# A change to a kernel

A Trainium2 kernel in Tile. Each change is traced through the code before it is run; then its result is given, and at the end why.

## The inputs

From the reference program:

~~~python
D_MODEL = 1024
BATCH = 1
SEQ = 512
DEPTH = 2
GRID_W = 64
CTX_LEN = 256
EXPAND = 2
D_INNER = EXPAND * D_MODEL
HG_HEAD_DIM = 128
HG_HEADS = D_INNER // HG_HEAD_DIM
HG_STREAMS = 5
FT_GROUPS = 8
FT_GROUP_DIM = D_INNER // FT_GROUPS
CHUNK = 64
N_MIXERS = 2
N_HGRN = (DEPTH + 1) // 2
N_FOURIER = DEPTH // 2
EPS = 1e-6
kernel_name = "hgrn2_fnet_interleaved_prefix_dit"
_drawn_inputs = setup_inputs
def setup_inputs(seed: int = 0) -> dict:
    key = jax.random.key(seed)
    ks = jax.random.split(key, 14)
    D, E = D_MODEL, D_INNER
    nrm = jax.random.normal
    return {
        'x': nrm(ks[0], (BATCH, SEQ, D), jnp.float32),
        'c': nrm(ks[1], (BATCH, D), jnp.float32),
        'ctx': nrm(ks[2], (BATCH, CTX_LEN, D), jnp.float32),
        'c_ctx': nrm(ks[3], (D,), jnp.float32),
        'ada_w': nrm(ks[4], (DEPTH, D, 3 * D), jnp.float32) * (0.5 * D ** -0.5),
        'ada_b': nrm(ks[5], (DEPTH, 3 * D), jnp.float32) * 0.01,
        'norm_g': 1.0 + 0.05 * nrm(ks[6], (DEPTH, D), jnp.float32),
        'hg_w_in': nrm(ks[7], (N_HGRN, D, HG_STREAMS * E), jnp.float32) * D ** -0.5,
        'hg_lb_logits': 0.5 * nrm(ks[8], (N_HGRN + 1, 2, E), jnp.float32),
        'hg_norm_g': 1.0 + 0.05 * nrm(ks[9], (N_HGRN, HG_HEAD_DIM), jnp.float32),
        'hg_w_out': nrm(ks[10], (N_HGRN, E, D), jnp.float32) * E ** -0.5,
        'ft_w_in': nrm(ks[11], (N_FOURIER, D, 2 * E), jnp.float32) * D ** -0.5,
        'ft_w_out': nrm(ks[12], (N_FOURIER, E, D), jnp.float32) * E ** -0.5,
        'final_g': 1.0 + 0.05 * nrm(ks[13], (D,), jnp.float32),
    }
def setup_inputs(seed=0):
    import zlib
    import numpy as np
    out = dict(_drawn_inputs(seed))
    spreads = {}
    factors = {'ctx': 8.0,
     'c_ctx': 8.0,
     'ada_b': 5.662,
     'norm_g': 3.503,
     'hg_lb_logits': 7.273,
     'hg_norm_g': 5.146}
    for name, (base, spread) in spreads.items():
        noise = np.random.default_rng([zlib.crc32(name.encode()), seed]).standard_normal(out[name].shape)
        drawn = base * np.exp(spread * noise) if base else spread * noise
        out[name] = __import__('jax').numpy.asarray(drawn.astype(out[name].dtype))
    for name, factor in factors.items():
        out[name] = (out[name] * factor).astype(out[name].dtype)
    return out
~~~

## The kernel

This version passes the check below. Parts that the changes do not touch are left out, as marked.

~~~python
from contextlib import ExitStack
import concourse.bass as bass
import concourse.tile as tile
from concourse import mybir
from concourse._compat import with_exitstack
F32 = mybir.dt.float32
F32R = mybir.dt.float32r
U8 = mybir.dt.uint8
AF = mybir.ActivationFunctionType
ALU = mybir.AluOpType
PSUM = bass.MemoryType.PSUM
P = 128
D = 1024
KT = D // P
T = 512
NT = T // P
TC = 256
NTC = TC // P
NH = 16
NG = 8
NF = 258
EPS = 1e-6
def view(t, off, dims):
    return bass.AP(t.tensor, t.offset + off, [t.ap[0]] + dims)
@with_exitstack
def hgrn_fourier_kernel(ctx: ExitStack, tc: tile.TileContext, a):
    nc = tc.nc
    v, s, g, pe = nc.vector, nc.scalar, nc.gpsimd, nc.tensor
    pc = ctx.enter_context(tc.tile_pool(name="pc", bufs=1))
    pw = ctx.enter_context(tc.tile_pool(name="pw", bufs=3))
    py = ctx.enter_context(tc.tile_pool(name="py", bufs=1))
    pd = ctx.enter_context(tc.tile_pool(name="pd", bufs=1, space=bass.MemoryType.DRAM))
    st_h = ExitStack()
    ph = st_h.enter_context(tc.tile_pool(name="ph", bufs=1))
    pp = ctx.enter_context(tc.tile_pool(name="pp", bufs=1, space=PSUM))
    def psum(tag, bufs, name):
        return pp.tile([P, 512], F32, tag=tag, name=name, bufs=bufs)
    def psP(name):
        return psum("P", 4, name)
    def psG(name):
        return psum("G", 2, name)
    def psM(name):
        return psum("M", 2, name)
    def split(hi, lo, src):
        s.activation(hi, src, AF.Copy)
        v.tensor_tensor(out=lo, in0=src, in1=hi.bitcast(F32), op=ALU.subtract)
    class Weights:
        def __init__(self, specs):
            self.specs, self.raw, self.parts = specs, [], []
        def loaded(self, n):
            while len(self.raw) <= min(n, len(self.specs) - 1):
                src, shape, _ = self.specs[len(self.raw)]
                j = len(self.raw)
                if src is None:
                    self.raw.append(None)
                    continue
                raw = pw.tile(shape, F32, tag="wr", name=f"wr{j}")
                nc.sync.dma_start(out=raw, in_=src)
                self.raw.append(raw)
        def halves(self, n):
            while len(self.parts) <= min(n, len(self.specs) - 1):
# ... lines 62 to 64 left out
                if j in pieces:
                    both = pw.tile([P, 2, KT // 2, P], F32R, tag="wh" if pieces[j] % 2 else "wl", name=f"wp{j}")
                    hi, lo = both[:, 0], both[:, 1]
                elif j == 3:
                    hi, lo = (p0.tile(shape, F32R, tag=f"junk{b}", name=f"wz{b}") for b in range(2))
                else:
                    hi = pw.tile(shape, F32R, tag="wh", name=f"wh{j}")
                    lo = pw.tile(shape, F32R, tag="wl", name=f"wl{j}")
                src = self.raw[j]
                if fold is not None:
                    src = fold(self, j)
                split(hi, lo, src)
                self.parts.append((hi, lo))
        def get(self, n):
            if n in pieces and pieces[n] < 5:
                self.halves(min(n + 4, n + 6 - pieces[n]))
            else:
                self.halves(n + 2 if n + 2 in pieces else n + 1)
            self.loaded(n + 3)
            return self.parts[n]
    def mm3(out, lh, ll, rh, rl, first, last):
        pe.matmul(out, lh, rh, start=first, stop=False)
        pe.matmul(out, lh, rl, start=False, stop=False)
        pe.matmul(out, ll, rh, start=False, stop=last)
    st_start = ExitStack()
    p0 = st_start.enter_context(tc.tile_pool(name="p0", bufs=1))
    ident = pc.tile([P, P], F32, name="ident")
    nc.sync.dma_start(out=ident, in_=a["ident"])
    vrow = p0.tile([P, P], F32, name="vrow")
    nc.sync.dma_start(out=vrow[:65, :], in_=a["vecs"])
    lrow = p0.tile([32, 2, P], F32, name="lrow")
    nc.sync.dma_start(out=lrow, in_=a["lbl"].rearrange("l r c -> r l c"))
    xs = p0.tile([P, NT + NTC, D], F32, name="xs")
    wa = {}
    def ada_load(d):
        wa[d] = []
        for j in range(2):
            h = KT // 2
            if d < 4:
                w = ph.tile([P, h, 256], F32, tag=f"t{2 * d + j}", name=f"wa{d}_{j}")
            else:
                w = p0.tile([P, h, 256], F32, name=f"wa{d}_{j}")
            nc.sync.dma_start(out=w, in_=a["ada_a"][d][:, j * h:(j + 1) * h, :])
            wa[d].append(w)
# ... lines 109 to 111 left out
    masks = pc.tile([P, 4, P], U8, name="masks")
    near_m = pc.tile([P, 32], U8, name="near_m")
    own_m = pc.tile([P, 32], F32, name="own_m")
    ones = pc.tile([P, 256], F32, name="ones")
    v.memset(ones, 1.0)
    ones_r = p0.tile([P, P], F32R, name="ones_r")
    v.tensor_copy(ones_r, ones[:, :P])
    nhalf = pc.tile([P, 8], F32, name="nhalf")
    g.memset(nhalf, -0.5)
    def keep_warm(n, name):
        wp = psG(name)
        for j in range(n):
            pe.matmul(wp, ones_r, view(ones_r, 0, [[0, 4], [1, P]]), start=True, stop=True)
# ... lines 125 to 127 left out
    vcol = pc.tile([P, 65], F32, name="vcol")
    v.tensor_copy(vcol, vp[:, :65])
    bp1 = pc.tile([P, 32], F32, name="bp1")
    v.tensor_scalar(out=bp1, in0=vcol[:, 16:48], scalar1=1.0, scalar2=None, op0=ALU.add)
    ngc = vcol[:, 64:65]
    lmx = p0.tile([32, P], F32, name="lmx")
    v.tensor_tensor(out=lmx, in0=lrow[:, 0, :], in1=lrow[:, 1, :], op=ALU.max)
    le = p0.tile([32, 2, P], F32, name="le")
    v.tensor_tensor(out=le, in0=lrow, in1=lmx.unsqueeze(1).broadcast_to([32, 2, P]), op=ALU.subtract)
    s.activation(le, le, AF.Exp)
    sgc = pc.tile([P, 16], F32, name="sgc")
    s.activation(sgc, vcol[:, 0:16], AF.Sigmoid)
    sel = p0.tile([P, 2], F32, name="sel")
# ... lines 141 to 143 left out
    scol = pc.tile([P, 2, KT], F32, name="scol")
    v.tensor_tensor(out=scol.rearrange("p a k -> p (a k)"), in0=vcol[:, 0:16], in1=sgc, op=ALU.mult)
    spad = p0.tile([P, KT, 32], F32, name="spad")
    g.memset(spad, 0.0)
    v.tensor_copy(spad[:, :, 0:2], scol.rearrange("p a k -> p k a"))
    v.tensor_tensor(out=lmx, in0=le[:, 0, :], in1=le[:, 1, :], op=ALU.add)
    v.reciprocal(lmx, lmx)
    v.tensor_tensor(out=lmx, in0=le[:, 0, :], in1=lmx, op=ALU.mult)
    lbc = pc.tile([P, 32], F32, name="lbc")
    omlb = pc.tile([P, 32], F32, name="omlb")
    def lower_bounds():
        lp = psM("lp")
        pe.transpose(lp[:, :32], lmx, ident[:32, :32])
        v.tensor_copy(lbc, lp[:, :32])
        v.tensor_scalar(out=omlb, in0=lbc, scalar1=-1.0, scalar2=1.0, op0=ALU.mult, op1=ALU.add)
    def rstd_of(ss, n, width, pool, name):
        r = pool.tile([P, n], F32, tag=f"rs{width}", name=f"rstd_{name}", bufs=4)
        g.tensor_scalar(out=r, in0=ss, scalar1=1.0 / width, scalar2=EPS, op0=ALU.mult, op1=ALU.add)
        g.tensor_tensor(out=r, in0=r, in1=nhalf[:, :n], op=ALU.pow)
        return r
    N = T + TC
    hlh = ph.tile([P, KT, N], F32R, name="hlh")
    hll = ph.tile([P, KT, N], F32R, name="hll")
    tiled = [t.rearrange("p k (n e c) -> p k e n c", e=2, c=P) for t in (hlh, hll)]
    mix = [None] * 4
    hlat = ([hlh[:, k, :T] for k in range(KT)], [hll[:, k, :T] for k in range(KT)])
    hctx = ([hlh[:, k, T:] for k in range(KT)], [hll[:, k, T:] for k in range(KT)])
    acol = pc.tile([P, KT, 2], F32, name="acol")
    bcol = pc.tile([P, KT, 2], F32, name="bcol")
    ss = p0.tile([P, NT + NTC], F32, name="ss")
    junk = [None, None]
    def square(n):
        if n < 2 or n == NT:
            for b in range(2):
                junk[b] = (p0 if n < NT else ph).tile([P, D], F32, tag=f"junk{b}" if n < NT else f"t{b}", name=f"junk{n}_{b}")
        if n % 2:
            v.scalar_tensor_tensor(out=junk[1], in0=xs[:, n, :], scalar=1.0, in1=xs[:, n, :], op0=ALU.mult, op1=ALU.mult,
                                   accum_out=ss[:, n:n + 1])
        else:
            s.activation(junk[0], xs[:, n, :], AF.Square, accum_out=ss[:, n:n + 1])
    def normalize(n):
        rst = rstd_of(ss[:, n:n + 1], 1, D, p0, f"x{n}")
        v.tensor_scalar(out=xs[:, n, :], in0=xs[:, n, :], scalar1=rst, scalar2=None, op0=ALU.mult)
    mcol = {}
    def ada_mm(d):
        rp = psM(f"rp{d}")
        for k in range(KT):
            j = 32 * (k % 4)
            pe.matmul(rp[j:j + 32, :256], spad[:, k, :], wa[d][k // 4][:, k % 4, :], start=(k < 4), stop=(k >= 4))
        row = p0.tile([P, 256], F32, tag="row", name=f"row{d}", bufs=2)
        s.activation(row, rp[:, :256], AF.Copy)
        mcol[d] = row
    def ada_cols(d):
        mp = psM(f"mp{d}")
        for h in range(2):
            pe.matmul(mp[:, h * 2:h * 2 + 2], mcol[d][:, h * P:(h + 1) * P], sel, start=True, stop=True)
        v.tensor_scalar(out=acol[:, d, :], in0=mp[:, 2:4], scalar1=bp1[:, 8 + d:9 + d],
                        scalar2=vcol[:, 48 + d:49 + d], op0=ALU.add, op1=ALU.mult)
        v.tensor_scalar(out=bcol[:, d, :], in0=mp[:, 0:2], scalar1=vcol[:, 16 + d:17 + d], scalar2=None, op0=ALU.add)
    turned = {}
    def turn(d, e):
        n0, n1 = ((0, NT), (NT, NT + NTC))[e]
        tp = turned[d, e] = psG(f"tp{d}_{e}")
        for n in range(n0, n1):
            pe.transpose(tp[:, (n - n0) * P:(n - n0 + 1) * P], xs[:, n, d * P:(d + 1) * P], ident)
    def modulate(d, e):
        n0, n1, th, tl = ((0, NT, *hlat), (NT, NT + NTC, *hctx))[e]
        w = (n1 - n0) * P
        tp = turned[d, e]
        s.activation(th[d], tp[:, :w], AF.Identity, scale=acol[:, d, e:e + 1], bias=bcol[:, d, e:e + 1])
        h32 = xs[:, n0:n1, d * P:(d + 1) * P]
        t3 = tp[:, :w].rearrange("p (n c) -> p n c", c=P)
        if e == 0 and d % 2:
            s.activation(h32, t3, AF.Identity, scale=acol[:, d, e:e + 1], bias=bcol[:, d, e:e + 1])
        else:
            v.tensor_scalar(out=h32, in0=t3, scalar1=acol[:, d, e:e + 1], scalar2=bcol[:, d, e:e + 1],
                            op0=ALU.mult, op1=ALU.add)
        v.tensor_tensor(out=tl[d].rearrange("p (n c) -> p n c", c=P), in0=h32,
                        in1=th[d].bitcast(F32).rearrange("p (n c) -> p n c", c=P), op=ALU.subtract)
    specs = []
    at = {}
    pieces = {}
    def spec(key, src, shape, fold=None):
        at[key] = len(specs)
        specs.append((src, shape, fold))
    def fold_piece(w, j):
        p = pieces[j]
        w.loaded(j - p + 1)
        f1, f2 = w.raw[j - p], w.raw[j - p + 1]
        a11, a12, a21, a22 = f1[:, :4], f1[:, 4:], f2[:, :4], f2[:, 4:]
        if p == 2:
            g.tensor_tensor(out=a21, in0=a21, in1=a22, op=ALU.add)
            g.tensor_tensor(out=a11, in0=a21, in1=a11, op=ALU.subtract)
        elif p == 4:
            g.tensor_tensor(out=a21, in0=a22, in1=a11, op=ALU.subtract)
        elif p == 5:
            g.tensor_tensor(out=a12, in0=a12, in1=a11, op=ALU.subtract)
        return (a11, a12, a11, a21, a21, a12, a22)[p]
    def head_specs(i):
        if i < 2:
            for st in (1, 2):
                spec(("w", i, st), a["hg_w"][i, st], [P, KT, P])
        else:
            for p in range(7):
                pieces[len(specs)] = p
                spec(("f", i, p), a["hg_w"][i, 1 + p] if p < 2 else None, [P, KT, P], fold_piece)
        for st in (0, 3):
            spec(("w", i, st), a["hg_w"][i, st], [P, KT, P])
    for pr in range(NH // 2):
        head_specs(2 * pr)
        for b in range(2):
            spec(("v", pr, b), a["hg_v"][pr, b], [P, 4, 256])
        head_specs(2 * pr + 1)
    for k in range(16):
        spec(("o0", 0, k), a["hg_wout"][k], [P, D])
    for k in range(13):
        spec(("o0", 1, k), a["hg_wout"][k], [P, D])
    def fold_sum(w, j):
        w.loaded(j + 1)
        eo = ph.tile([P, KT, P], F32, tag="hc11", name=f"eo{j}")
        v.tensor_tensor(out=eo, in0=w.raw[j], in1=w.raw[j + 1], op=ALU.add)
        return eo
    def fold_diff(w, j):
        eo = ph.tile([P, KT, P], F32, tag="hc11", name=f"eo{j}")
        v.tensor_tensor(out=eo, in0=w.raw[j - 1], in1=w.raw[j], op=ALU.subtract)
        return eo
    EARLY = 3
    zl = [(gr, sl) for gr in range(NG) for sl in range(2)]
    for j in range(EARLY):
        spec(("z",) + zl[j], a["ft_w"][zl[j][0], 2 + zl[j][1]], [P, KT, P])
    for gr in range(NG):
        spec(("u", gr, 0), a["ft_w"][gr, 0], [P, KT, P], fold_sum)
        spec(("u", gr, 1), a["ft_w"][gr, 1], [P, KT, P], fold_diff)
        for j in range(max(EARLY, 2 * gr + 2), min(16, 2 * gr + 4)):
            spec(("z",) + zl[j], a["ft_w"][zl[j][0], 2 + zl[j][1]], [P, KT, P])
    def fold_gate(w, j):
        v.tensor_tensor(out=w.raw[j], in0=w.raw[j], in1=gates[1], op=ALU.mult)
        return w.raw[j]
    for k in range(16):
        spec(("o1", k), a["ft_wout"][k], [P, D], fold_gate)
    W = Weights(specs)
    FIRST = (1, 2, 0, 3)
    with tc.manual_schedule(engines={mybir.EngineType.PE, mybir.EngineType.Activation, mybir.EngineType.DVE}):
        first = {}
        def product(j, k):
            st = FIRST[j]
            if k == 0:
                first[st] = psP(f"first{st}")
            mm3(first[st], W.parts[j][0][:, k, :], W.parts[j][1][:, k, :], hlat[0][k], hlat[1][k], k == 0, k == KT - 1)
        W.loaded(0)
        ada_load(1)
        ada_load(2)
        W.loaded(1)
        ada_load(3)
        ada_load(4)
        W.loaded(2)
        for d in range(5, KT):
            ada_load(d)
        W.loaded(3)
        for n in range(NTC):
            nc.sync.dma_start(out=xs[:, NT + n, :], in_=a["ctx"][n * P:(n + 1) * P, :])
        mraw = p0.tile([P, 5, P], F32, name="mraw")
        nc.sync.dma_start(out=mraw, in_=a["masks"][:, :5, :])
        keep_warm(24, "warm1")
        for n in range(NT):
            square(n)
        for n in range(NT):
            normalize(n)
        ada_mm(0)
        keep_warm(3, "warm2")
        todo = {2: [(0, 0), (1, 0)], 3: [(0, 1), (1, 1), (2, 0), (2, 1)]}
        for d in range(KT):
# ... lines 316 to 333 left out
        for j in range(3):
            product(j, KT - 2)
        for n in range(NT, NT + NTC):
            normalize(n)
        for j in range(3):
            product(j, KT - 1)
        g.tensor_copy(masks, mraw[:, 1:])
        for t, src in ((own_m, ident), (near_m, mraw[:, 0, :])):
            msum = p0.tile([P, 32], F32, tag="msum", name=f"msum{t.name}", bufs=2) if t is near_m else own_m
            g.tensor_tensor(out=msum, in0=src[:, 0:32], in1=src[:, 32:64], op=ALU.add)
            for j in (64, 96):
                g.tensor_tensor(out=msum, in0=msum, in1=src[:, j:j + 32], op=ALU.add)
            if t is near_m:
                g.tensor_copy(near_m, msum)
        for d in range(2):
            turn(d, 1)
        for d in range(KT):
            modulate(d, 1)
            product(3, d)
            if d + 2 < KT:
                turn(d + 2, 1)
    st_start.close()
    grow = [pd.tile([1, D], F32, name=f"grow{j}") for j in range(2)]
    gates = [None, None]
    yd = [pd.tile([P, T], F32, name=f"yd{i}") for i in range(13)]
    a1 = pc.tile([P, KT], F32, name="a1")
    b1 = pc.tile([P, KT], F32, name="b1")
    st_hgrn = ExitStack()
    sp = st_hgrn.enter_context(tc.tile_pool(name="sp", bufs=1))
    def mixes():
        for t in range(4):
            mix[t] = [ph.tile([P, KT // 2, N // 2], F32R, tag=f"t{2 * t + b}", name=f"mix{t}_{b}") for b in range(2)]
        for k in range(KT // 2):
            whole = []
            for e, tag in enumerate(("ar", "acc")):
                t = sp.tile([P, D], F32, tag=tag, name=f"whole{k}_{e}")
                kk = 4 * e + k
                g.tensor_tensor(out=t[:, :N], in0=hlh[:, kk, :].bitcast(F32), in1=hll[:, kk, :].bitcast(F32), op=ALU.add)
                w = t[:, :N].rearrange("p (n e c) -> p e n c", e=2, c=P)
                whole += [w[:, 0], w[:, 1]]
            b11, b12, b21, b22 = whole
            yield
            g.tensor_tensor(out=b22, in0=b22, in1=b12, op=ALU.subtract)
            g.tensor_tensor(out=b12, in0=b12, in1=b11, op=ALU.subtract)
            g.tensor_tensor(out=b11, in0=b22, in1=b11, op=ALU.add)
            g.tensor_tensor(out=b21, in0=b21, in1=b11, op=ALU.subtract)
            yield
            for t, src in ((2, b22), (0, b12), (1, b11), (3, b21)):
                split(*(mix[t][b][:, k, :].rearrange("p (n c) -> p n c", c=P) for b in range(2)), src)
                if t in (0, 3):
                    yield
    def ada_rest():
        todo = [(j, k) for j in range(4) for k in range(KT)]
        raws = []
        def fetch():
            if len(raws) < len(todo):
                j, k = todo[len(raws)]
                raw = sp.tile([P, D], F32, tag="ar", name=f"ar{j}_{k}")
                nc.sync.dma_start(out=raw, in_=a["ada_r"][j, k])
                raws.append(raw)
        fetch()
        for j in (0, 1, 2, 3):
            acc = sp.tile([P, D], F32, tag="acc", name=f"acc{j}")
            if j in (0, 3):
                v.memset(acc, 0.0)
                nc.sync.dma_start(out=acc[0:1, :], in_=a["brow"][(0 if j == 0 else 1):(1 if j == 0 else 2), :])
            for k in range(KT):
                yield
                raw = raws[j * KT + k]
                if k == 0 and j in (1, 2):
                    s.activation(acc, raw, AF.Copy, scale=scol[:, 0, k:k + 1])
                else:
                    s.activation(raw, raw, AF.Copy, scale=scol[:, 0, k:k + 1])
                    g.tensor_tensor(out=acc, in0=raw, in1=acc, op=ALU.add)
                fetch()
            yield
            if j in (0, 3):
                for h in range(2):
                    q = psM(f"gtp{j}_{h}")
                    pe.matmul(q, ones[:, :P], acc[:, h * 512:(h + 1) * 512], start=True, stop=True)
                    s.activation(acc[0:1, h * 512:(h + 1) * 512], q[0:1, :], AF.Copy)
                nc.sync.dma_start(out=grow[0 if j == 0 else 1], in_=acc[0:1, :])
            else:
                q = psM(f"gtp{j}")
                for d in range(KT):
                    pe.matmul(q[:, d:d + 1], acc[:, d * P:(d + 1) * P], ones[:, 0:1], start=True, stop=True)
                if j == 1:
                    v.tensor_tensor(out=b1, in0=q[:, :KT], in1=vcol[:, 32:40], op=ALU.add)
                else:
                    v.tensor_tensor(out=a1, in0=q[:, :KT], in1=bp1[:, 24:32], op=ALU.add)
                    v.tensor_tensor(out=a1, in0=a1, in1=vcol[:, 56:64], op=ALU.mult)
    LAST = 13
    vt_of = {}
    ys = []
    rr = sp.tile([P, 2, TC], F32, name="rr")
    v.memset(rr, 1.0)
    def proj_v(pr):
        vt = sp.tile([P, NT + NTC, 256], F32, tag="vt", name=f"vt{pr}", bufs=2)
        vt_of[pr] = vt
        hl = [W.get(at["v", pr, b]) for b in range(2)]
        for m in range(0, NT + NTC, 2):
            ps_ = psP(f"vps{pr}_{m}")
            for i in range(2):
                n = m + i
                (th, tl), n0 = (hlat, n) if n < NT else (hctx, n - NT)
                for k in range(KT):
                    wh, wl = hl[k // 4]
                    lh, ll = th[k][:, n0 * P:(n0 + 1) * P], tl[k][:, n0 * P:(n0 + 1) * P]
                    mm3(ps_[:, i * 256:(i + 1) * 256], lh, ll, wh[:, k % 4, :], wl[:, k % 4, :], k == 0, k == KT - 1)
                if i == 0:
                    yield None
            s.activation(vt[:, m:m + 2, :].rearrange("p a b -> p (a b)"), ps_, AF.Copy)
            yield None
    def lat_proj(ps_, wh, wl, th, tl):
        for k in range(KT):
            mm3(ps_, wh[:, k, :], wl[:, k, :], th[:, k, :], tl[:, k, :], k == 0, k == KT - 1)
            if k == KT // 2 - 1:
                yield None
    def proj(i):
        ff = sp.tile([P, 2, N], F32, tag="ff", name=f"ff{i}", bufs=2)
        z4 = sp.tile([P, 4, T], F32, tag="z4", name=f"z4_{i}", bufs=2)
        def gate(st):
            col = (st - 1) * NH + i
            s.activation(ff[:, 2 - st, :], ff[:, 2 - st, :], AF.Identity, scale=omlb[:, col:col + 1], bias=lbc[:, col:col + 1])
            s.activation(z4[:, 1 + st, :], ff[:, 2 - st, :T], AF.Identity, scale=-1.0, bias=1.0)
        q = sp.tile([P, T], F32, tag="q", name=f"q{i}", bufs=2)
        zs = sp.tile([P, T], F32, tag="zs", name=f"zs{i}", bufs=2)
        def silu(pl, dst):
            s.activation(dst, pl, AF.Sigmoid)
            v.tensor_tensor(out=dst, in0=pl, in1=dst, op=ALU.mult)
            if dst is q:
                v.tensor_tensor(out=z4[:, 0:2, :], in0=ff[:, :, :T], in1=q.unsqueeze(1).broadcast_to([P, 2, T]), op=ALU.mult)
        if i == 0:
            for st in (1, 2):
                s.activation(ff[:, 2 - st, :T], first[st], AF.Sigmoid)
            for st in (1, 2):
                wh, wl = W.get(at["w", i, st])
                pcx = psG(f"pfc{st}")
                for k in range(KT):
                    mm3(pcx[:, :TC], wh[:, k, :], wl[:, k, :], hctx[0][k], hctx[1][k], k == 0, k == KT - 1)
                s.activation(ff[:, 2 - st, T:], pcx[:, :TC], AF.Sigmoid)
                gate(st)
            silu(first[0], q)
            silu(first[3], zs)
            W.get(at["w", i, 3])
            yield scan(i, ff, z4, q, zs)
            return
        if i == 1:
            for st in (1, 2):
                wh, wl = W.get(at["w", i, st])
                pl = psP(f"pf{i}_{st}")
                yield from lat_proj(pl, wh, wl, hlh[:, :, :T], hll[:, :, :T])
                s.activation(ff[:, 2 - st, :T], pl, AF.Sigmoid)
                yield None
                pcx = psP(f"pfc{i}_{st}")
                for k in range(KT):
                    mm3(pcx[:, :TC], wh[:, k, :], wl[:, k, :], hctx[0][k], hctx[1][k], k == 0, k == KT - 1)
                s.activation(ff[:, 2 - st, T:], pcx[:, :TC], AF.Sigmoid)
                gate(st)
                yield None
        else:
            yield from blocks(i, ff, gate)
        for st, dst in ((0, q), (3, zs)):
            wh, wl = W.get(at["w", i, st])
            pl = psP(f"pq{i}_{st}")
            yield from lat_proj(pl, wh, wl, hlh[:, :, :T], hll[:, :, :T])
            silu(pl, dst)
            if st == 0:
                yield None
            else:
                yield scan(i, ff, z4, q, zs)
    def blocks(i, ff, gate):
        base = at["f", i, 0]
        nh = N // 2
        def out(st, half):
            return ff[:, 2 - st].rearrange("p (n e c) -> p e n c", e=2, c=P)[:, half]
        def tri(t):
            return t[:, :nh].rearrange("p (n c) -> p n c", c=P)
        def prod(p, rhs):
            acc = psP(f"px{i}_{p}")
            hi, lo = W.get(base + p)
            for k in range(KT // 2):
                mm3(tri(acc), hi[:, k, :], lo[:, k, :], rhs(0, k), rhs(1, k), k == 0, k == KT // 2 - 1)
            return acc
        def block(kh, half):
            return lambda b, k: tiled[b][:, kh * 4 + k, half]
        def mixed(t):
            return lambda b, k: mix[t][b][:, k, :].rearrange("p (n c) -> p n c", c=P)
        def kept(acc, name):
            c = sp.tile([P, nh], F32, tag="cc", name=f"{name}{i}", bufs=2)
            s.activation(c, acc[:, :nh], AF.Copy)
            return c
        def add(eng, dst, x, y):
            eng.tensor_tensor(out=dst, in0=x, in1=y, op=ALU.add)
        u = kept(prod(0, block(0, 0)), "u")
        yield None
        add(v, out(1, 0), tri(prod(1, block(1, 0))), tri(u))
        yield None
        add(v, u, prod(2, mixed(1))[:, :nh], u)
        yield None
        c5 = kept(prod(3, mixed(0)), "c5")
        add(g, out(1, 1), tri(u), tri(c5))
        yield None
        add(v, u, prod(4, mixed(2))[:, :nh], u)
        add(g, out(2, 1), tri(u), tri(c5))
        yield None
        add(v, out(1, 1), tri(prod(5, block(1, 1))), out(1, 1))
        s.activation(ff[:, 1, :], ff[:, 1, :], AF.Sigmoid)
        gate(1)
        yield None
        add(v, out(2, 0), tri(prod(6, mixed(3))), tri(u))
        s.activation(ff[:, 0, :], ff[:, 0, :], AF.Sigmoid)
        gate(2)
        yield None
    def scan(i, ff, z4, q, zs):
        vc = (i % 2) * P
        st = sp.tile([P, 2, NT, P], F32, tag="st", name=f"st{i}")
        kct = sp.tile([P, 4, P], F32, tag="os", name=f"kct{i}")
        def ctx_decay():
            v.tensor_tensor_scan(out=rr[:, 1, TC - 2::-1], data0=ff[:, 1, N - 1:T:-1], data1=ones[:, :TC - 1],
                                 initial=1.0, op0=ALU.mult, op1=ALU.mult)
            v.tensor_tensor_scan(out=rr[:, 0, 1:TC], data0=ff[:, 0, T:N - 1], data1=ones[:, :TC - 1],
                                 initial=1.0, op0=ALU.mult, op1=ALU.mult)
            s.activation(ff[:, :, T:], ff[:, :, T:], AF.Identity, scale=-1.0, bias=1.0)
            v.tensor_tensor(out=ff[:, :, T:], in0=ff[:, :, T:], in1=rr, op=ALU.mult)
        def ctx_turn():
            tp = psM(f"ctp{i}")
            for e in range(2):
                for n in range(NTC):
                    b = e * 2 + n
                    pe.transpose(tp[:, b * P:(b + 1) * P], ff[:, 1 - e, T + n * P:T + (n + 1) * P], ident)
            s.activation(kct.rearrange("p a b -> p (a b)"), tp, AF.Copy)
        def ctx_state():
            vt = vt_of[i // 2]
            sps = psM(f"s0_{i}")
            for e in range(2):
                for n in range(NTC):
                    pe.matmul(sps[:, e * P:(e + 1) * P], kct[:, e * 2 + n, :], vt[:, NT + n, vc:vc + P],
                              start=(n == 0), stop=(n == NTC - 1))
            s.activation(st[:, 0, 0, :], sps[:, :P], AF.Copy)
            s.activation(st[:, 1, NT - 1, :], sps[:, P:2 * P], AF.Copy)
        extra = {1: ctx_decay, 3: ctx_turn, 6: ctx_state}
        am = sp.tile([P, NT, P], F32, tag="am", name=f"am{i}")
        def side(h):
            kk = sp.tile([P, T], F32, tag="kk", name=f"kk{i}_{h}", bufs=2)
            s.activation(view(kk, 0, [[2 * h, T // (2 * h)], [h, 2], [1, h]]),
                         view(z4, 2 * T, [[2 * h, T // (2 * h)], [T + h, 2], [1, h]]), AF.Copy)
            return kk
        def sums(srcs):
            gp = psM(f"cs{i}")
            for e, src in enumerate(srcs):
                for j in range(4):
                    pe.matmul(gp[32 * j:32 * j + 32, e * P:(e + 1) * P], ones[:, :32],
                              view(src, 32 * j, [[P, NT], [1, 32]]), start=True, stop=True)
            return [view(gp, e * P, [[32, NT], [1, 32]]) for e in range(2)]
        def level_mask(lev):
            return masks[:, lev - 1, :].unsqueeze(1).broadcast_to([P, NT, P])
        ks = sp.tile([P, T], F32, tag="kk", name=f"ks{i}", bufs=2)
        v.tensor_tensor(out=ks, in0=z4[:, 2, :], in1=z4[:, 3, :], op=ALU.add)
        v.tensor_tensor(out=ks, in0=ks, in1=q, op=ALU.mult)
        pn = sp.tile([P, T], F32, tag="kk", name=f"pn{i}", bufs=2)
# ... lines 595 to 598 left out
        for lev in range(7):
# ... lines 600 to 615 left out
            if lev == 0:
                own, near = sums((ks, pn))
                amc = sp.tile([P, NT, 32], F32, tag="amc", name=f"amc{i}")
                v.tensor_tensor(out=amc, in0=own, in1=own_m.unsqueeze(1).broadcast_to([P, NT, 32]), op=ALU.mult)
                v.copy_predicated(amc, near_m.unsqueeze(1).broadcast_to([P, NT, 32]), near)
                for j in range(4):
                    c = slice(32 * j, 32 * j + 32)
                    s.activation(am[c, :, c], amc[c], AF.Copy)
            if lev < 6:
                kk = side(2 * h)
            if lev > 0:
                g3 = gp.rearrange("p (n t) -> p n t", n=NT)
                if lev >= 5:
                    for j in range(0, P, h):
                        c = slice(j, j + h)
                        o = slice(j ^ h, (j ^ h) + h)
                        s.activation(am[c, :, o], g3[c, :, o], AF.Copy)
                else:
                    v.copy_predicated(am, level_mask(lev), g3)
            tn = sp.tile([P, 2, nb // 2], F32, tag=f"tt{lev}", name=f"tt{i}_{lev}")
# ... lines 636 to 643 left out
        kt = [sp.tile([P, 3, P], F32, tag="kk", name=f"kt{i}_{e}", bufs=2) for e in range(2)]
        for e in range(2):
            tp = psM(f"ktp{i}_{e}")
            for n in range(3):
                c0 = (n + e) * P
                pe.transpose(tp[:, n * P:(n + 1) * P], z4[:, 2 + e, c0:c0 + P], ident)
            s.activation(kt[e].rearrange("p a b -> p (a b)"), tp[:, :3 * P], AF.Copy)
        yield
        for e in range(2):
# ... lines 653 to 666 left out
        os_ = sp.tile([P, NT, P], F32, tag="os", name=f"os{i}")
        oss = sp.tile([P, NT], F32, tag="oss", name=f"oss{i}", bufs=2)
# ... lines 669 to 672 left out
        for n in range(NT):
            s.activation(os_[:, n, :], op[:, n * P:(n + 1) * P], AF.Copy, scale=r[:, n:n + 1])
        yield
        tp = psM(f"otp{i}")
        for n in range(NT):
            pe.transpose(tp[:, n * P:(n + 1) * P], os_[:, n, :], ident)
        y = py.tile([P, T], F32, tag="y" if i < LAST else f"y{i}", name=f"y{i}")
# ... lines 680 to 683 left out
    acc0 = {}
    def acc_of(m, hf):
        if (m, hf) not in acc0:
            acc0[m, hf] = (psP, psP, psG, psM)[m](f"o0a{m}_{hf}")
        return acc0[m, hf]
    back = [(k, 0) for k in range(LAST)], [(k, 1) for k in range(LAST)]
    got = {}
    def y_fetch(k, r, ahead):
        n = back[r].index((k, r))
        for kk, _ in back[r][:n + 1 + ahead]:
            if (kk, r) not in got:
                t = got[kk, r] = (fp if r else sp).tile([P, 256], F32, tag="yr" if r else "cc", name=f"yr{r}_{kk}",
                                                        bufs=3 if r else 2)
                nc.sync.dma_start(out=t, in_=yd[kk][:, r * 256:(r + 1) * 256])
        return got[k, r]
    def y_parts(k, r, late=True):
        y2 = (fp if late else sp).tile([P, 2, 256], F32R, tag="o0y" if late else "q", name=f"o0y{r}_{k}", bufs=2)
        src = ys[k][:, r * 256:(r + 1) * 256] if k >= LAST else y_fetch(k, r, 2 if late else 1)
        split(y2[:, 0], y2[:, 1], src)
        return y2
    def out0_step(k, y2, w, m, hf, first, last):
        c, cm = slice(hf * 512, hf * 512 + 512), slice((m % 2) * P, (m % 2) * P + P)
        mm3(acc_of(m, hf), y2[:, 0, cm], y2[:, 1, cm], w[0][:, c], w[1][:, c], first, last)
    def out0_early():
        for k in range(LAST):
            w = W.get(at["o0", 0, k])
            y2 = y_parts(k, 0, False)
            for m in range(2):
                for hf in range(2):
                    out0_step(k, y2, w, m, hf, k == 0, False)
            yield
    def out0_late():
        for k in range(LAST, 16):
            w = W.get(at["o0", 0, k])
            for r in range(2):
                y2 = y_parts(k, r)
                for m in (2 * r, 2 * r + 1):
                    for hf in range(2):
                        out0_step(k, y2, w, m, hf, r == 1 and k == LAST, r == 0 and k == 15)
            yield
        held = []
        for k in range(LAST):
            held.append((k, y_parts(k, 1), W.get(at["o0", 1, k])))
            if k == LAST - 2:
                continue
            for m, hfs in ((2, (0, 1)), (3, (0,)), (3, (1,))) if k == LAST - 1 else ((2, (0, 1)), (3, (0, 1))):
                for kk, y2, w in held:
                    for hf in hfs:
                        out0_step(kk, y2, w, m, hf, False, kk == LAST - 1)
            held = []
            yield
    def projections():
        for pr in range(NH // 2):
            yield from proj(2 * pr)
            yield from proj_v(pr)
            yield from proj(2 * pr + 1)
    scans = []
    side_work = ada_rest()
    mix_work = mixes()
    step = 0
    def advance():
        while scans:
            try:
                next(scans[0])
                return
            except StopIteration:
                scans.pop(0)
    for made in projections():
        advance()
        if made is not None:
            scans.append(made)
        step += 1
        next(mix_work, None)
        if step > 30 and step % 3 == 0:
            next(side_work, None)
    filler = out0_early()
    for k in range(LAST):
        advance()
        next(filler)
    while scans:
        advance()
    for _ in side_work:
        pass
    st_hgrn.close()
    st_h.close()
    fp = ctx.enter_context(tc.tile_pool(name="fp", bufs=1))
    ph = ctx.enter_context(tc.tile_pool(name="ph1", bufs=1))
    x1 = fp.tile([P, NT, D], F32, name="x1")
    ss1 = fp.tile([P, 2 * NT], F32, name="ss1")
    xn = [[fp.tile([P, D], F32R, tag=f"xn{n}_{b}", name=f"xn{n}_{b}") for b in range(2)] for n in range(NT)]
    h1h = ph.tile([P, KT, T], F32R, tag="hlh", name="h1h")
    h1l = ph.tile([P, KT, T], F32R, tag="hll", name="h1l")
    tabs, dg = [], [None] * NT
    def table(n):
        traw = pw.tile([P, 2, NF], F32, tag="wr", name=f"traw{n}")
        nc.sync.dma_start(out=traw, in_=a["tab"][:, n])
        tab = fp.tile([P, 2, 2, NF], F32R, tag=f"tb{n}", name=f"tab{n}")
        split(tab[:, :, 0, :], tab[:, :, 1, :], traw)
        tabs.append(tab)
    for n in range(NT):
        nc.sync.dma_start(out=x1[:, n, :], in_=a["x"][n * P:(n + 1) * P, :])
    for j in range(2):
        gates[j] = fp.tile([P, D], F32, tag=f"gate{j}", name=f"gate{j}")
        nc.sync.dma_start(out=gates[j], in_=grow[j].broadcast_to([P, D]))
    def residual(n, acc):
        for hf in range(2):
            c = slice(hf * 512, hf * 512 + 512)
            t = fp.tile([P, 512], F32, tag="jk", name=f"res{n}_{hf}", bufs=2)
            v.tensor_tensor(out=t, in0=acc[hf], in1=gates[0][:, c], op=ALU.mult)
            v.tensor_tensor(out=x1[:, n, c], in0=x1[:, n, c], in1=t, op=ALU.add)
    def sum_sq(dst, col, src, name):
        for hf in range(2):
            c = slice(hf * 512, hf * 512 + 512)
            jk = fp.tile([P, 512], F32, tag="jk", name=f"{name}{hf}", bufs=2)
            s.activation(jk, src[:, c], AF.Square, accum_out=dst[:, 2 * col + hf:2 * col + hf + 1])
        tot = fp.tile([P, 1], F32, tag="tot", name=f"{name}t", bufs=2)
        v.tensor_tensor(out=tot, in0=dst[:, 2 * col:2 * col + 1], in1=dst[:, 2 * col + 1:2 * col + 2], op=ALU.add)
        return rstd_of(tot, 1, D, fp, name)
    def tail0(n, acc):
        residual(n, acc)
        r = sum_sq(ss1, n, x1[:, n, :], f"x1_{n}")
        dg[n] = fp.tile([P, P], F32, tag="dg", name=f"dg{n}", bufs=2)
        v.tensor_scalar(out=dg[n], in0=ident, scalar1=r, scalar2=None, op0=ALU.mult)
        s.activation(xn[n][0], x1[:, n, :], AF.Copy, scale=r)
        v.scalar_tensor_tensor(out=xn[n][1], in0=x1[:, n, :], scalar=r, in1=xn[n][0].bitcast(F32),
                               op0=ALU.mult, op1=ALU.subtract)
    def turn1(d, r):
        tp = (psP if r == 0 else psM)(f"h1t{d}_{r}")
        for m in range(2):
            pe.matmul(tp[:, m * P:(m + 1) * P], x1[:, 2 * r + m, d * P:(d + 1) * P], dg[2 * r + m], start=True, stop=True)
        c = slice(r * 256, (r + 1) * 256)
        s.activation(h1h[:, d, c], tp[:, :256], AF.Identity, scale=a1[:, d:d + 1], bias=b1[:, d:d + 1])
        h32 = fp.tile([P, 256], F32, tag="jk", name=f"h132_{d}_{r}", bufs=2)
        if r == 0:
            s.activation(h32, tp[:, :256], AF.Identity, scale=a1[:, d:d + 1], bias=b1[:, d:d + 1])
        else:
            v.tensor_scalar(out=h32, in0=tp[:, :256], scalar1=a1[:, d:d + 1], scalar2=b1[:, d:d + 1],
                            op0=ALU.mult, op1=ALU.add)
        v.tensor_tensor(out=h1l[:, d, c], in0=h32, in1=h1h[:, d, c].bitcast(F32), op=ALU.subtract)
    dft = ph.tile([P, 2, 4, P], F32R, tag="hc10", name="dft")
    def channel_table():
        draw = pw.tile([P, 4, P], F32, tag="wr", name="draw")
        nc.sync.dma_start(out=draw, in_=a["dft"])
        split(dft[:, 0], dft[:, 1], draw)
    def acc_row(m):
        return [acc0[m, hf] for hf in range(2)]
# ... lines 830 to 841 left out
    def z_act(key, zp):
        j = (2 * key[0] + key[1]) % 4
        zz = (ph if j == 3 else fp).tile([P, T], F32, tag="hc00" if j == 3 else f"zz{j}", name=f"zz{key[0]}_{key[1]}")
        s.activation(zz, zp, AF.Sigmoid)
        v.tensor_tensor(out=zz, in0=zp, in1=zz, op=ALU.mult)
        zs_of[key] = zz
    def z_full(key):
        wh, wl = W.get(at[("z",) + key])
        zp = psP(f"zp{key[0]}_{key[1]}")
        for k in range(KT):
            mm3(zp, wh[:, k, :], wl[:, k, :], h1h[:, k, :], h1l[:, k, :], k == 0, k == KT - 1)
        z_act(key, zp)
    def z_half(zp, wp, r):
        c = slice(r * 256, (r + 1) * 256)
        for k in range(KT):
            mm3(zp[:, c], wp[0][:, k, :], wp[1][:, k, :], h1h[:, k, c], h1l[:, k, c], k == 0, k == KT - 1)
# ... lines 858 to 867 left out
    for d in range(KT):
        for e in range(2):
# ... lines 870 to 873 left out
            if e == 0:
                htp = ph.tile([P, 2, 2, NF], F32R, tag=f"ht{d}", name=f"ht{d}")
            ht = htp[:, e]
            s.activation(ht[:, 0, :], hp[:, :NF], AF.Copy, scale=a1[:, d:d + 1])
            v.scalar_tensor_tensor(out=ht[:, 1, :], in0=hp[:, :NF], scalar=a1[:, d:d + 1], in1=ht[:, 0, :].bitcast(F32),
                                   op0=ALU.mult, op1=ALU.subtract)
            if e == 0:
                h0 = fp.tile([P, 2], F32, tag="h0", name=f"h0_{d}", bufs=2)
# ... lines 882 to 884 left out
                v.tensor_copy(ht[:, 0, 0:1], h0[:, 1:2])
                v.tensor_tensor(out=ht[:, 1, 0:1], in0=h0[:, 1:2], in1=ht[:, 0, 0:1].bitcast(F32), op=ALU.subtract)
            hx[e][d] = ht
    wm = pw.tile([P, KT, NG], F32, tag="wr", name="wm")
    nc.sync.dma_start(out=wm, in_=a["ft_mid"])
    wmh = ph.tile([P, KT, P], F32R, tag="hc00", name="wmh")
    wml = ph.tile([P, KT, P], F32R, tag="hc01", name="wml")
# ... lines 892 to 897 left out
    mid8 = fp.tile([NG, NF], F32, tag="jk", name="mid8", bufs=2)
    v.tensor_copy(mid8, mp[:NG, :NF])
    mid = []
    for b in range(2):
        m = fp.tile([1, NG // 2, NF], F32, tag=f"tb{b}", name=f"mid{b}")
# ... lines 903 to 905 left out
    for gr in range(NG):
        u2 = fp.tile([P, 2, 2, NF], F32R, tag=f"tb{2 + gr % 2}", name=f"u{gr}")
# ... lines 908 to 924 left out
        y2 = fp.tile([P, 2, T], F32, tag=f"xn{gr // 2}_{gr % 2}", name=f"yf{gr}")
# ... lines 926 to 931 left out
    fg = fp.tile([P, D], F32, tag="gate0", name="fg")
    nc.sync.dma_start(out=fg, in_=a["fg"].broadcast_to([P, D]))
    ss2 = fp.tile([P, 2 * NT], F32, name="ss2")
# ... lines 935 to 937 left out
    def finish(m):
        for hf in range(2):
            c = slice(hf * 512, hf * 512 + 512)
            v.scalar_tensor_tensor(out=x1[:, m, c], in0=x1[:, m, c], scalar=rs[m], in1=fg[:, c],
                                   op0=ALU.mult, op1=ALU.mult)
            nc.sync.dma_start(out=a["out"][m * P:(m + 1) * P, c], in_=x1[:, m, c])
    for k in range(16):
        wh, wl = W.get(at["o1", k])
        y2 = fp.tile([P, 2, T], F32R, tag=f"tb{k % 4}", name=f"o1y{k}")
# ... lines 947 to 950 left out
        for m, hfs in [(m, (0, 1)) for m in range(3)] + ([(3, (0, 1))] if k < 15 else [(3, (0,)), (3, (1,))]):
            for hf in hfs:
                for (kk, wh, wl, y2) in held:
                    c, cm = slice(hf * 512, hf * 512 + 512), slice(m * P, (m + 1) * P)
                    mm3(banks[m][hf], y2[:, 0, cm], y2[:, 1, cm], wh[:, c], wl[:, c], kk == 0, kk == 15)
            if k == 15 and hfs[-1] == 1:
                for hf in range(2):
                    c = slice(hf * 512, hf * 512 + 512)
# ... lines 959 to 1018 left out
def kernel(**inputs):
    import concourse.bacc as bacc
    from concourse.bass_utils import run_bass_kernel_spmd
    nc = bacc.Bacc("TRN2", target_bir_lowering=False, num_devices=1, dynamic_dma_scratch_size=1024)
    arrays = _layouts(**inputs)
    aps = {k: nc.dram_tensor(k, t.shape, mybir.dt.from_np(t.dtype), kind="ExternalInput").ap() for k, t in arrays.items()}
    aps["out"] = nc.dram_tensor("out", (T, D), F32, kind="ExternalOutput").ap()
    with tile.TileContext(nc) as tc:
        hgrn_fourier_kernel(tc, aps)
    got = run_bass_kernel_spmd(nc, [arrays], core_ids=[0])
    return got.results[0]["out"].reshape(1, T, D)
~~~

## The check

Each version is built for the chip and then run in the instruction-level simulator with its race detector on. The run must end, and the outputs must be finite and agree with the reference within bounds. A version can fail by a data race, a semaphore race, a deadlock, NaN or inf, wrong values, a read of memory that it has not written, or a refusal by the build. The simulator fills memory that was never written with NaN and refuses most reads of bytes that still belong to an earlier tile. Tile gives a tile its slot at its first write; tiles of one tag take their slots in the order in which the code first writes them, while other ready work may be reordered; a deadlock over slots is found when the kernel is built. The race detector takes semaphore waits and drains, with what follows from them, as order. Queue order serves between TensorE's matmuls and transposes, except in the row-tile case below; on another engine it does not order a compute instruction's write after an earlier compute instruction's read, whatever the distance. It also counts as data races, when nothing orders them, two engines on one PSUM bank and 32-partition quadrant, reads included; two matmuls from different row tiles of one tiling mode into one bank and quadrant; and two Pool instructions in which different Q7 cores both read or both write the same 16 partitions, the cores being counted from each operand's start partition. A wait on an engine's compute instruction covers its earlier compute instructions. Most reads of SBUF or PSUM bytes last written under another tensor's name are refused, padding included.

## Change 1, to the kernel above

~~~diff
--- before.py
+++ after.py
@@ -223,6 +223,7 @@
     specs = []
     at = {}
     pieces = {}
+    PLAIN = 4
     def spec(key, src, shape, fold=None):
         at[key] = len(specs)
         specs.append((src, shape, fold))
@@ -232,15 +233,15 @@
         f1, f2 = w.raw[j - p], w.raw[j - p + 1]
         a11, a12, a21, a22 = f1[:, :4], f1[:, 4:], f2[:, :4], f2[:, 4:]
         if p == 2:
-            g.tensor_tensor(out=a21, in0=a21, in1=a22, op=ALU.add)
-            g.tensor_tensor(out=a11, in0=a21, in1=a11, op=ALU.subtract)
+            v.tensor_tensor(out=a21, in0=a21, in1=a22, op=ALU.add)
+            v.tensor_tensor(out=a11, in0=a21, in1=a11, op=ALU.subtract)
         elif p == 4:
-            g.tensor_tensor(out=a21, in0=a22, in1=a11, op=ALU.subtract)
+            v.tensor_tensor(out=a21, in0=a22, in1=a11, op=ALU.subtract)
         elif p == 5:
-            g.tensor_tensor(out=a12, in0=a12, in1=a11, op=ALU.subtract)
+            v.tensor_tensor(out=a12, in0=a12, in1=a11, op=ALU.subtract)
         return (a11, a12, a11, a21, a21, a12, a22)[p]
     def head_specs(i):
-        if i < 2:
+        if i < PLAIN:
             for st in (1, 2):
                 spec(("w", i, st), a["hg_w"][i, st], [P, KT, P])
         else:
@@ -403,8 +404,8 @@
                 if k == 0 and j in (1, 2):
                     s.activation(acc, raw, AF.Copy, scale=scol[:, 0, k:k + 1])
                 else:
-                    s.activation(raw, raw, AF.Copy, scale=scol[:, 0, k:k + 1])
-                    g.tensor_tensor(out=acc, in0=raw, in1=acc, op=ALU.add)
+                    v.scalar_tensor_tensor(out=acc, in0=raw, scalar=scol[:, 0, k:k + 1], in1=acc,
+                                           op0=ALU.mult, op1=ALU.add)
                 fetch()
             yield
             if j in (0, 3):
@@ -478,7 +479,7 @@
             W.get(at["w", i, 3])
             yield scan(i, ff, z4, q, zs)
             return
-        if i == 1:
+        if i < PLAIN:
             for st in (1, 2):
                 wh, wl = W.get(at["w", i, st])
                 pl = psP(f"pf{i}_{st}")
@@ -753,8 +754,9 @@
         if made is not None:
             scans.append(made)
         step += 1
-        next(mix_work, None)
-        if step > 30 and step % 3 == 0:
+        if step % 3 == 0:
+            next(mix_work, None)
+        if step > 54 and step % 3 == 0:
             next(side_work, None)
     filler = out0_early()
     for k in range(LAST):
~~~

### Trace

1. The diff in order.
 - Hunk 1 adds `PLAIN = 4`.
 - Hunk 2 moves four `fold_piece` adds and subtracts from `g` to `v`, in place on the raw tiles (tag "wr"). `head_specs` gives heads 2 and 3 two plain entries in place of seven pieces.
 - Hunk 3 replaces a ScalarE scale and a Pool add by one `v.scalar_tensor_tensor` on tags "ar" and "acc".
 - Hunk 4 sends heads 2 and 3 through the plain branch of `proj`, on psP banks and `ff`.
 - Hunk 5 advances `mix_work` only when `step % 3 == 0`, and starts `side_work` after step 54. Tags "ar", "acc" and t0 to t7 are concerned.

2. `fold_piece` operands. For p=2 the pair is `a21 = a21 + a22`, then `a11 = a21 - a11`. All operands are F32 SBUF tiles on 128 partitions, so VectorE may take them, and both SBUF inputs start in quadrant 0. The second instruction reads what the first wrote; Tile records that dependency and emits the wait, which matters because the Trainium skill's VectorE page says the drain alone does not protect a read after a write on that engine. The outputs coincide exactly with one input, and `tensor_tensor` has no 2-port mode. Nothing wrong here.

3. Spec indices. Pair 0 takes 0..9. Pair 1 now takes w2 at 10..13, v1 at 14 and 15, and w3 at 16..19. Head 4's pieces are 20..26 and its w entries are 27 and 28. Does `at["w", 2, 1]` exist for the new branch? `if i < PLAIN` in `head_specs` writes it, and `proj` uses the same bound. `get(18)` sees 20 in `pieces` and calls `halves(20)`. That calls `fold_piece` with p=0 and `loaded(21)`, which leaves raws 19, 20, 21 in three "wr" slots. The old code entered pieces at 10 from `get(8)` with the same distances. `halves` is partly left out; the printed part has no constant tied to head 2 (`j == 3` is unmoved).

4. Is the plain product the same mathematics? Product 0 is a11·b11 with a11 = `f1[:, :4]`. Product 1 is a12·b21, and their sum goes to `out(1, 0)`. That is the plain contraction of `hg_w[i, 1]` over k=0..7 for even chunks, so the stored array is the unfolded weight and the plain branch reads it correctly. `_layouts` is left out; the printed use is consistent with this.

5. The ada hunk. `acc = raw * scol + acc` has raw and acc in SBUF and a [P, 1] scalar. For j=0 and 3, `acc` is first written by `v.memset` and the DMA; for j=1 and 2, k=0 takes `s.activation(acc, raw, ...)`. No read of `acc` precedes a write. Raw is no longer rewritten, and no later reader wants the scaled value. The line is sound.

6. Timing of `mixes`. The loop body does `step += 1`, then `if step % 3 == 0: next(mix_work, None)`. Per k the generator yields four times:
 - after the two `whole` sums;
 - after the three Pool differences and one Pool sum;
 - after `t in (0, 3)` for t=0, with t=2 and t=0 split;
 - again after t=3, with t=1 and t=3 split.

 So next 1 makes k=0 sums, next 2 the three differences and the sum of b22 and b11, next 3 splits 2 and 0, and next 4 splits 1 and 3. For k=3 these are nexts 13, 14, 15 and 16. Next 16 now comes at step 48. Before the change it came at step 16.

7. When is the first mix read? Yields are counted by hand.
 - `proj(0)`: one (step 1).
 - `proj_v(0)`: m=0, 2, 4 with two yields each, six (steps 2..7).
 - `proj(1)`: per st one in `lat_proj` and two `yield None`, so six; then st 0 and 3 give two each, four (steps 8..17).
 - `proj(2)`, now plain: ten (18..27).
 - `proj_v(1)`: six (28..33).
 - `proj(3)`: ten (34..43).
 - `proj(4)` enters `blocks`. `u = kept(prod(0, ...))` yields as step 44, and `prod(1, ...)` yields as step 45.

 On the resumption after step 45 the code runs `add(v, u, prod(2, mixed(1))[:, :nh], u)`, before step 46.

8. How far has the generator come by then? Steps 3, 6, ..., 45 are 15 nexts; the one at step 45 runs before the resumption. Next 15 ends after the split of t=0 for k=3. The split of t=1 for k=3 belongs to next 16, at step 48. In `prod` the loop `for k in range(KT // 2)` runs k=0..3 with `rhs(0, k)` = `mix[1][0][:, k, :]` and `rhs(1, k)` = `mix[1][1][:, k, :]`. The k=0, 1, 2 quarters were written at nexts 4, 8 and 12 (steps 12, 24, 36). The k=3 quarter has no earlier write in the code.

9. Could Tile put the write first? Dependencies follow the traced order: the matmul is traced before the split, so the split becomes a write after a read and must wait. Reordering cannot rescue it. A Python failure does not come first either, since `mix[1]` was filled with tiles at next 1.

10. What do those bytes hold? `mix1_b` is [P, 4, 384] F32R, 6144 bytes, tags t2 and t3; k=3 is bytes 4608..6143. The earlier tenants `wa1_0` and `wa1_1` are [P, 4, 256] F32, 4096 bytes. `junk` uses only t0 and t1. No printed line wrote bytes 4608..6143 of those slots, so the matmul reads memory never written. Any old content there would belong to another name and be refused as well.

11. Other late parts. `prod(3, mixed(0))` runs after step 46, and t=0 for k=3 was made at step 45, so it is in time. `prod(4, mixed(2))` is in time too. `prod(6, mixed(3))` runs after step 49, when next 16 is done. Only `mixed(1)` is early, by one generator turn.

12. `side_work` after step 54 first runs at step 57, past step 48 where the last mix source is used, so the shared "ar" and "acc" tags are free in code order. The remaining six pairs have 11+6+11 = 28 steps each, giving 211 in all; steps 57..210 supply 52 nexts against about 36 yields, so ada_rest finishes.

13. Weighing. The folds, the ada accumulate and the plain branch hold. The slowed `mixes` leaves the k=3 quarter of `mix1_0` and `mix1_1` unwritten when head 4's third product reads it, on every schedule. NaN into `px4_2` would follow from the same read. The forecast is a read of unwritten memory, met before any comparison of values.

Verdict before the run: it reads memory that it has not written, or goes out of bounds (chance of passing: 3 in 100).

### Result

The version read memory that it had not written, or went out of bounds.

~~~text
RuntimeError: Attempt to read data for sbuf tensor mix1_0_829 (id: 111) accessed memory that's uninitialized
~~~

## Trying a fix

Step 8 found this: `mix1_0` in the message is `mix[1][0]`, whose k=3 quarter waits for next 16 at step 48. A repair needs 16 turns by step 45; every second step supplies them by step 32 and keeps the pacing slowed.

~~~diff
--- before.py
+++ after.py
@@ -755,5 +755,5 @@
             scans.append(made)
         step += 1
-        if step % 3 == 0:
+        if step % 2 == 0:
             next(mix_work, None)
         if step > 54 and step % 3 == 0:
~~~

Turn 16 now falls at step 32, before head 4 starts its blocks after step 43, so every quarter of all four mixes precedes its reads. The tiles and their sizes stay the same, and `side_work` still begins at step 57, after the last use of "ar" and "acc" by `mixes`. A slot deadlock from the altered interleaving, or a fault in the folds or plain heads hidden behind the early stop, remains possible but looks unlikely. Chance of passing: 90 in 100.

The patched version passed the check.

The run confirms that 16 turns by step 32 remove the read of unwritten bytes, and that nothing behind it fails the check; the patched version was not run on a chip. The patch cures the fault. It gives up part of the slowdown, one turn per two steps instead of three. Sixteen turns are needed only while `mixes` yields four times per `k`: dropping 0 from `if t in (0, 3)` would leave 12 turns, done at step 36 under the change's own `step % 3` (not run). No run tested another hunk alone.

## Why change 1 failed

Rule, from the code: dependencies follow the traced order, so each slice's split must be traced before the product that reads it; a split traced afterwards becomes a write after a read.

In the first kernel one `next` per step put turn 16 at step 16, and head 2, then the first folded head, traced `prod(2, mixed(1))` only after step 19.

A chip would be harmed (not run): the matmul would multiply whatever those bytes hold, and head 4's forget gates would carry it.

The trace in hindsight. The forecast of a read of unwritten memory was right. Steps 7 and 8 decided it, and their counts hold on a recount, as does the slot size in step 10. Step 2's sentence on outputs that coincide with an input does not cover p=4, where `a21` is written from `a22` and `a11` without overlap; its conclusion stands.

Steps 3 and 4 rested partly on `halves` and `_layouts`, parts of which or all of which are left out. The patched version keeps the moved folds, the VectorE accumulate and the plain branch and passes, so the check found no fault in them together. The trace named no second fault, and none appeared.

To carry over. When a change alters the pace of a generator that produces tiles, or moves it or its consumers in a step loop, count for each slice the `next` on which it is written and the step on which its own first reader is traced, down to whether the turn runs before the consumer resumes.
